# A change to a kernel

A Trainium2 kernel in raw Bass. Each change is traced through the code before it is run; then its result is given, and at the end why.

## The inputs

From the reference program:

~~~python
D_MODEL = 1024
BATCH = 1
SEQ = 1024
DEPTH = 1
DEC_BATCH = 8
DEC_SEQ = 1
PAST_LEN = 1024
PAGE_SIZE = 128
N_ADA = 6
EPS = 1e-6
NEG_INF = -1e30
ROPE_THETA = 500000.0
MLA_HEADS = 8
Q_LORA = 256
KV_LORA = 128
QK_NOPE = 64
QK_ROPE = 32
QK_DIM = QK_NOPE + QK_ROPE
V_HEAD = 64
LAT_DIM = KV_LORA + QK_ROPE
Q_BLOCK = 128
DIL_GROUPS = ((128, 1), (512, 4), (2048, 16))
N_DIL_GROUPS = 3
DIL_HEADS = 4
DIL_HEAD_DIM = 128
ROT_DIM = DIL_HEAD_DIM // 4
PEER_HEADS = 8
N_KEYS = 128
N_EXPERTS = N_KEYS * N_KEYS
PK_DIM = 256
PK_HALF = PK_DIM // 2
PEER_TOPK = 16
PEER_BLOCK = 256
O_KVL = Q_LORA
O_KR = O_KVL + KV_LORA
O_DIL = O_KR + QK_ROPE
O_GATE = O_DIL + 3 * N_DIL_GROUPS * DIL_HEADS * DIL_HEAD_DIM
IN_COLS = O_GATE + 2 * D_MODEL
MLA_OUT = MLA_HEADS * V_HEAD
DIL_OUT = DIL_HEADS * DIL_HEAD_DIM
kernel_name = 'hybrid_mla_dilated_peer_step'
~~~

The reference program's inputs, by name, type and shape:

~~~text
x_prompt: float32 [1, 1024, 1024]
x_sample: float32 [8, 1, 1024]
c_prompt: float32 [1, 1024]
c_sample: float32 [8, 1024]
cache_latent: float32 [1, 80, 128, 160]
state_dil0: float32 [1, 8, 128, 2, 4, 128]
state_dil1: float32 [1, 8, 512, 2, 4, 128]
state_dil2: float32 [1, 8, 1024, 2, 4, 128]
page_table: int32 [8, 8]
norm_mix_g: float32 [1, 1024]
norm_ffn_g: float32 [1, 1024]
w_ada: float32 [1, 1024, 6144]
b_ada: float32 [1, 6144]
w_in: float32 [1, 1024, 7072]
g_q_lora: float32 [1, 256]
g_kv_lora: float32 [1, 128]
w_uq: float32 [1, 256, 8, 96]
w_uk: float32 [1, 128, 8, 64]
w_uv: float32 [1, 128, 8, 64]
g_mla_qn: float32 [1, 96]
g_mla_kn: float32 [1, 96]
g_dil_qn: float32 [1, 128]
g_dil_kn: float32 [1, 128]
w_branch_mla: float32 [1, 512, 1024]
w_branch_dil: float32 [1, 512, 1024]
w_out: float32 [1, 1024, 1024]
w_pq: float32 [1, 1024, 2048]
sub_keys: float32 [1, 8, 2, 128, 128]
expert_u: float32 [1, 16384, 1024]
expert_v: float32 [1, 16384, 1024]
~~~

## The kernel

This version passes the check below. Parts that the changes do not touch are left out, as marked.

~~~python
from contextlib import ExitStack
import concourse.bass as bass
import numpy as np
from concourse import mybir
F32 = mybir.dt.float32
F32R = mybir.dt.float32r
I32 = mybir.dt.int32
U32 = mybir.dt.uint32
ACT = mybir.ActivationFunctionType
ALU = mybir.AluOpType
AX = mybir.AxisListType
P = 128
D = 1024
KD = D // P
NPR = 1024
NSA = 8
TOK = NPR + NSA
GBLK = 64
CH = TOK // 3
NCH = 3
TILES = [(t * P, P) for t in range(NPR // P)] + [(NPR, NSA)]
EPS = 1e-6
NEG = -1e30
THETA = 500000.0
QL, KVL, ROPE, NOPE = 256, 128, 32, 64
QK = NOPE + ROPE
LAT = KVL + ROPE
MH, VH = 8, 64
GROUPS = ((128, 1), (512, 4), (2048, 16))
NG, DH, DE = 3, 4, 128
GW = DH * DE
RH = 16
PAGE, NPAGE, PAST = 128, 8, 1024
PH, NK, TOPK = 8, 128, 16
ADA = 6
MSCALE = QK ** -0.5
DSCALE = DE ** -0.5
# ... lines 38 to 42 left out
        self.sem, self.n, self.off = sem, 0, None
# ... lines 44 to 50 left out
        self.base, self.per = self.n, per
# ... lines 52 to 58 left out
    def take(self, eng, sem, times=1):
# ... lines 60 to 73 left out
    def sem(self, name):
        self.stage_sems.append(self.nc.alloc_semaphore(name))
        return self.stage_sems[-1]
# ... lines 77 to 80 left out
def setup(nc, c, ctx, IN, OUT):
    def sem(name):
        return ctx.enter_context(nc.semaphore(name))
    def sb(name, shape, dt=F32):
        return ctx.enter_context(nc.sbuf_tensor(name, shape, dt))
    c.nc, c.IN, c.OUT = nc, IN, OUT
    c.psum = ctx.enter_context(nc.psum_tensor("banks", [P, 8, 512], F32))
    c.ps = [c.psum[:, i] for i in range(8)]
    c.vstep = Steps(sem("vector_step"))
    c.astep = Steps(sem("scalar_step"))
    c.eps = sb("eps", [P, 1])
    c.mod = sb("mod", [P, ADA, KD, 1 + NSA])
    c.gs = sb("gain_scale", [P, 2, KD, 1 + NSA])
    c.gT = sb("gainsT", [P, 2 * KD + 2 + 1])
    c.dram = {}
    def scratch(name, shape):
        c.dram[name] = nc.dram_tensor(name, shape, F32, kind="Internal").ap()
# ... lines 98 to 103 left out
    c.dram["tail_pick"] = nc.dram_tensor("tail_pick", (NSA, PH * TOPK), U32, kind="Internal").ap()
def right_side(c, ctx, tensors):
    return [ctx.enter_context(c.nc.sbuf_tensor(name, shape, F32, side="right")) for name, shape in tensors.items()]
def same_place(c, ctx, shape, tensors, **side):
    found = []
    for name, dt in tensors[:-1]:
        with c.nc.sbuf_tensor(name, shape, dt, **side) as t:
            found.append(t)
    return found + [ctx.enter_context(c.nc.sbuf_tensor(tensors[-1][0], shape, tensors[-1][1], **side))]
R_KVL, R_QN, R_KN, R_DQ, R_DK = 0, KVL, KVL + QK, KVL + 2 * QK, KVL + 2 * QK + DE
# ... lines 114 to 121 left out
    for k in range(n):
        ins = pe.matmul(bank[:, 0:CH], c.ones[:, :], sq[:, k, :], start=(k == 0), stop=(k == n - 1))
    ins.then_inc(done, 1)
def add_bias(dve, c, first, products):
    tiles = slice(first * KD, (first + 2) * KD)
    c.vstep(dve, dve.tensor_tensor(
        c.mod[:].rearrange("p a k n -> p (a k) n")[:, tiles], products.rearrange("p (m n) -> p m n", n=1 + NSA),
# ... lines 129 to 137 stand in the diff
        sb = lambda name, shape: ctx.enter_context(nc.sbuf_tensor(name, shape, F32))
        cT = sb("cT", [P, KD, 1 + NSA])
# ... lines 140 to 162 stand in the diff
                                 (c.rot, "rot"), (c.masks, "masks"), (c.iota, "iota")):
# ... lines 164 to 249 stand in the diff
    c.vstep(dve, dve.reciprocal(inv, root))
    c.vstep(dve, dve.tensor_tensor(x, x, inv.unsqueeze(2).to_broadcast([n, heads, width]), ALU.mult))
    c.vstep(dve, dve.tensor_tensor(x, x, gain[0:n].unsqueeze(1).to_broadcast([n, heads, width]), ALU.mult))
def rotate(dve, c, out, x, rot, tmp, done=None):
    n, heads = x.shape[0], x.shape[1]
    if len(rot.shape) == 2:
        rot = rot[0:n].unsqueeze(1).to_broadcast([n, heads, 2 * RH])
    cos, sin = rot[:, :, 0:RH], rot[:, :, RH:2 * RH]
    x1, x2 = x[:, :, 0:RH], x[:, :, RH:2 * RH]
# ... lines 259 to 264 left out
    ins = dve.tensor_tensor(out[:, :, RH:2 * RH], t[2], t[3], ALU.add)
# ... lines 266 to 269 left out
def stage_mla_project(c):
    nc, IN, OUT = c.nc, c.IN, c.OUT
    HB = MH // 2
    with ExitStack() as ctx:
        sb = lambda t, shape: ctx.enter_context(nc.sbuf_tensor("mp_" + t, shape, F32))
# ... lines 275 to 280 left out
        sq = [sb(f"sq{i}", [P, 2, CH]) for i in range(2)]
        inv = sb("inv", [P, TOK])
# ... lines 283 to 290 left out
        tmp = sb("tmp", [P, 4, MH, RH])
# ... lines 292 to 296 left out
        A, B, KV, TR, KN, V, X0, X1 = c.ps
# ... lines 298 to 300 left out
        with nc.Block() as block:
            @block.sync
            def _(sp):
                for m in range(2):
                    sp.dma_start(w_q[:, m], IN["w_q"][m]).then_inc(s["w_in"], 16)
                for dst, src in ((w_kv, "w_kv"), (w_uq, "w_uq"), (w_uk, "w_uk"), (w_uv, "w_uv")):
                    sp.dma_start(dst[:], IN[src]).then_inc(s["w_in"], 16)
                for t, (t0, n) in enumerate(TILES):
                    sp.wait_ge(s["lat"], t + 1)
                    dst = OUT["latent_prompt"][t0:t0 + n] if n == P else OUT["latent_sample"]
                    sp.dma_start(dst, lat[t % 2][0:n, :]).then_inc(lat_out[t % 2], 16)
                for i in range(2):
                    sp.wait_ge(lat_out[i], 16 * ((len(TILES) + 1 - i) // 2))
            @block.tensor
            def _(pe):
                tn = Turn()
                pe.wait_ge(s["w_in"], 96)
# ... lines 318 to 323 left out
                for i in range(NCH):
                    tn.take(pe, s["zsq"])
                    if i == 2:
                        pe.wait_ge(s["root"], 1)
# ... lines 328 to 344 left out
                def turn_heads(t, x, mm, copied, fin):
                    n = TILES[t][1]
                    pe.wait_ge(fin, t + 1)
                    for half, bank in ((0, X0), (1, X1)):
# ... lines 349 to 355 left out
                        ins.then_inc(mm, 1)
# ... lines 357 to 373 left out
            def _(act):
                for i in range(NCH):
                    for m in range(2):
                        act.wait_ge(s["zq"], m * NCH + i + 1)
# ... lines 378 to 383 left out
                for i in range(NCH):
                    act.wait_ge(s["zsum"], i + 1)
                    act.activation(inv[:, i * CH:(i + 1) * CH], c.ps[6 + i % 2][:, 0:CH], ACT.Sqrt,
                                   scale=1.0 / QL, bias=c.eps[:]).then_inc(s["root"], 1)
                for t, (t0, n) in enumerate(TILES):
                    if t:
                        act.wait_ge(s["qT_mm"], 2 * t)
                    for half, bank in ((0, A), (1, B)):
# ... lines 392 to 397 left out
                        act.activation(qsq[0:n, hs, :], src, ACT.Square).then_inc(s["q_copy"], 1)
# ... lines 399 to 407 left out
                    act.activation(one[0:n, 1:2], one[0:n, 0:1], ACT.Sqrt, scale=1.0 / KVL,
                                   bias=c.eps[0:n]).then_inc(s["kv_root"], 1)
# ... lines 410 to 481 left out
def stage_attention(c, name, heads, width, QT, KT, V, span, finish, normed):
# ... lines 483 to 486 left out
    HW = heads * width
    turns = []
# ... lines 489 to 493 left out
    with ExitStack() as ctx:
        sb = lambda t, shape: ctx.enter_context(nc.sbuf_tensor(f"{name}_{t}", shape, F32))
# ... lines 496 to 523 left out
        with nc.Block() as block:
# ... lines 525 to 549 left out
            def _(act):
                def exps(u):
# ... lines 552 to 558 left out
                    for j in range(0, w, 512):
                        n = min(512, w - j)
                        acc = ot[:, HW + heads + h:HW + heads + h + 1] if j == 0 else rs[:, 2 + u % 2:3 + u % 2]
                        ins = act.activation(prob[u % 2][:, j:j + n], S[u % 2][j // 512][:, 0:n], ACT.Exp,
                                             bias=ot[:, HW + h:HW + h + 1], accum_out=acc)
# ... lines 564 to 630 left out
            def _(sp):
                finish.sync(sp, o, s)
            @block.gpsimd
            def _(pool):
                finish.gpsimd(pool)
# ... lines 636 to 659 left out
def stage_mla_sample(c):
    nc, IN = c.nc, c.IN
    R = MH * NSA
# ... lines 663 to 665 left out
    with ExitStack() as ctx:
        sb = lambda t, shape, dt=F32: ctx.enter_context(nc.sbuf_tensor("ms_" + t, shape, dt))
        table = sb("page_table", [1, NSA * NPAGE], I32)
        rows = sb("rows", [P, NSA * NPAGE, LAT])
# ... lines 670 to 672 left out
        diag = sb("diag", [R, NSA])
# ... lines 674 to 680 left out
        tmp = sb("tmp", [P, 4, NPAGE, RH])
# ... lines 682 to 686 left out
        sc = sb("scores", [R, PAST + NSA])
# ... lines 688 to 690 left out
        cx = sb("ctx", [P, R])
# ... lines 692 to 697 left out
            def _(sp):
                sp.dma_start(table[:], IN["page_table"]).then_inc(s["table"], 16)
                sp.wait_ge(s["table"], 16)
                for b in range(NSA):
                    with sp.Fori(b * NPAGE, (b + 1) * NPAGE) as i:
                        page = sp.value_load(table[0:1, bass.ds(i, 1)], min_val=0, max_val=IN["cache"].shape[0] - 1)
                        sp.dma_start(rows[:, bass.ds(i, 1), :].rearrange("p o d -> p (o d)"),
                                     IN["cache"][bass.ds(page, 1)].rearrange("o p d -> (o p) d"))\
                          .then_inc(pages_in[b], 16)
# ... lines 707 to 865 left out
def stage_dilated_project(c, g, w, wh, wl, sb):
    nc, IN, OUT = c.nc, c.IN, c.OUT
    NB = len(TILES)
    if True:
        z = [sb(f"z{i}", [P, DH, DE]) for i in range(3)]
        sq = sb("zsq", [P, DH, DE])
        st = [sb(f"zst{i}", [P, 3, DH]) for i in range(2)]
        tmp = sb("ztmp", [P, 4, DH, RH])
        s = {t: c.sem(f"dp{g}_{t}") for t in
             "h_hi h_lo w_hi w_lo mm zcopy zsq ss root fin tr trc vcopy k_out v_out".split()}
        w_in = [c.sem(f"dp{g}_w{i}") for i in range(3)]
# ... lines 877 to 887 left out
        def stored(v):
# ... lines 889 to 905 left out
        with nc.Block() as block:
            @block.gpsimd
            def _(pool):
                for ch in range(1 if g else 0, 3):
                    if ch == 2:
                        pool.wait_ge(s["mm"], NB)
                    pool.dma_start(w[ch % 2][:], IN["w_dil"][ch * NG + g]).then_inc(w_in[ch], 16)
            @block.sync
            def _(sp):
                for v in range(n_norm):
                    lots = z_stores(v)
                    if lots:
                        sp.wait_ge(s["fin"], v + 1)
                    for rows, dst in lots:
                        sp.dma_start(dst, z[v % 3][rows].rearrange("p h d -> p (h d)")).then_inc(k_out[v % 3], 16)
                count = 0
                for b in range(NB):
                    lots = tail_rows(OUT, g, b, 1) if b < NB - 1 else [(slice(0, NSA), OUT[f"dil{g}_sample"][:, 1, :])]
                    if lots:
                        sp.wait_ge(s["vcopy"], b + 1)
                    for rows, dst in lots:
                        src = c.dV[rows, b, :] if b < NB - 1 else c.dvs[:, g, :]
                        sp.dma_start(dst, src).then_inc(s["v_out"], 16)
                        count += 1
                sp.wait_ge(s["v_out"], 16 * count)
                for i in range(3):
                    sp.wait_ge(k_out[i], stored(n_norm - 3 + i))
# ... lines 933 to 962 left out
            def _(act):
# ... lines 964 to 974 left out
                for v, (ch, b) in enumerate(units):
# ... lines 976 to 983 left out
                    else:
# ... lines 985 to 994 left out
                        act.activation(st[v % 2][0:n, 1], st[v % 2][0:n, 0], ACT.Sqrt, scale=1.0 / DE,
                                       bias=c.eps[0:n]).then_inc(s["root"], 1)
# ... lines 997 to 999 left out
            def _(dve):
                tn = Turn()
                low_parts(dve, 0)
                for v in range(n_norm):
                    ch, b = units[v]
                    n = TILES[b][1]
                    if b == NB - 1:
                        low_parts(dve, ch + 1)
                    gain = c.rows[:, R_DQ:R_DQ + DE] if ch == 0 else c.rows[:, R_DK:R_DK + DE]
                    x, t = z[v % 3][0:n], st[v % 2]
                    dve.wait_ge(s["zsq"], v + 1)
                    dve.tensor_reduce(t[0:n, 0], sq[0:n], AX.X, ALU.add).then_inc(s["ss"], 1)
                    normed_rows(dve, c, x, t[0:n, 0], t[0:n, 1], t[0:n, 2], gain, DE, s["root"], tn, None)
                    rotate(dve, c, x[:, :, 0:ROPE], x[:, :, 0:ROPE], c.rot[:, 1 + g, b], tmp, s["fin"])
# ... lines 1014 to 1027 left out
        self.w_in = [c.sem(f"da{g}_w_in{j}") for j in range(4)]
# ... lines 1029 to 1062 left out
def stage_combine_and_sample(c):
    nc, IN = c.nc, c.IN
    W = GW + 2 * DH
    NT = NPR // P
    R = DH * NSA
    KROWS = [128, 128, 64]
    NB = 2
    with ExitStack() as ctx:
        sb = lambda t, shape, dt=F32: ctx.enter_context(nc.sbuf_tensor("cs_" + t, shape, dt))
# ... lines 1072 to 1081 left out
        diag = sb("diag", [R, NSA])
        sc = x[0][0:R, 0, 0:NG * (P + NSA)].rearrange("p (g k) -> p g k", g=NG)
# ... lines 1084 to 1087 left out
        x_in = [c.sem(f"cs_x_in{i}") for i in range(2)]
        kv_in = [c.sem(f"cs_kv_in{i}") for i in range(NB)]
        pairs = [(g, b) for g in range(NG) for b in range(0, NSA, 2)]
        after = {t: [i for i in range(len(pairs)) if i * NT // len(pairs) == t] for t in range(NT)}
        N0, N1, N2, N3, N4 = c.ps[2:7]
        with nc.Block() as block:
            @block.sync
            def _(sp):
                sp.dma_start(diag[:], IN["diag"][0:R]).then_inc(s["mask"], 16)
                for t in range(NT):
                    if t >= 2:
                        sp.wait_ge(s["y"], t - 1)
                    sp.dma_start(x[t % 2][:], c.dram["o_group"][:, t * P:(t + 1) * P, :]
                                 .rearrange("g p w -> p g w")).then_inc(x_in[t % 2], 16)
                    for i in after[t]:
                        g, b = pairs[i]
                        if i >= NB:
                            sp.wait_ge(s["kT"], i - NB + 1)
                            sp.wait_ge(s["vv"], i - NB + 1)
                        n, step = KROWS[g], GROUPS[g][1]
                        src = IN[f"state{g}"][b:b + 2, 0:step * (n - 1) + 1:step, :].rearrange("b p f -> p b f")
                        sp.dma_start(kv[i % NB][0:n], src).then_inc(kv_in[i % NB], 16)
                        q = c.dram["q_dil_sample"][g, b * GW:(b + 2) * GW].unsqueeze(0).to_broadcast([n, 2 * GW])
                        sp.dma_start(qb[i % NB][0:n].rearrange("p b f -> p (b f)"), q).then_inc(kv_in[i % NB], 16)
            @block.gpsimd
            def _(pool):
                pool.memset(sT[:], NEG).then_inc(s["zero"], 1)
            @block.vector
            def _(dve):
                def weights(t):
                    X = x[t % 2]
                    nm, sm = X[:, :, GW:GW + DH], X[:, :, GW + DH:W]
                    dve.wait_ge(x_in[t % 2], 16 * (t // 2 + 1))
# ... lines 1121 to 1146 left out
                def keys(i):
# ... lines 1148 to 1152 left out
                    dve.tensor_reduce(sT[0:n, g, :, b:b + 2], q.rearrange("p b (h e) -> p h b e", e=DE),
                                      AX.X, ALU.add).then_inc(s["kT"], 1)
# ... lines 1155 to 1174 left out
                dve.tensor_scalar(sc, sc, st[:, 2:3], None, ALU.mult).then_inc(s["norm"], 1)
# ... lines 1176 to 1178 left out
            def _(act):
                for t in range(NT):
                    act.wait_ge(s["diff"], t + 1)
                    act.activation(e[:], e[:], ACT.Exp).then_inc(s["exp"], 1)
                    for i in after[t]:
                        g, b = pairs[i]
                        n = KROWS[g]
                        act.wait_ge(kv_in[i % NB], 32 * (i // NB + 1))
                        act.activation(V[g][0:n, b:b + 2, :], kv[i % NB][0:n, :, GW:], ACT.Copy).then_inc(s["vv"], 1)
                    act.wait_ge(s["turn"], t + 1)
                    act.activation(c.o_dilT[:, :, t * P:(t + 1) * P],
                                   c.ps[t % 2][:].rearrange("p (k q) -> p k q", q=P), ACT.Copy).then_inc(s["copy"], 1)
                act.wait_ge(s["nmax"], 1)
                act.activation(sc, sc, ACT.Exp, bias=st[:, 0:1], accum_out=st[:, 1:2]).then_inc(s["s_exp"], 1)
                act.wait_ge(s["pt"], 1)
                act.activation(pT[:], N2[:, 0:NG * R].rearrange("p (g r) -> p g r", r=R), ACT.Copy).then_inc(s["ptc"], 1)
                act.activation(pTn[:], N3[0:NSA, 0:NG * R].rearrange("p (g r) -> p g r", r=R), ACT.Copy)\
                   .then_inc(s["ptc"], 1)
# ... lines 1197 to 1236 left out
def stage_mix(c):
    nc, IN = c.nc, c.IN
    KO = GW // P
    with ExitStack() as ctx:
        sb = lambda t, shape, dt=F32: ctx.enter_context(nc.sbuf_tensor("mx_" + t, shape, dt))
        wb = [sb(f"w_branch{i}", [P, 2 * KO, P]) for i in range(2)]
        wh = [sb(f"w_high{i}", [P, 2 * KD, P], F32R) for i in range(2)]
        w, wl = zip(*(same_place(c, ctx, [P, 2 * KD, P], [(f"mx_w{i}", F32), (f"mx_w_low{i}", F32R)])
                      for i in range(2)))
        y, yl = same_place(c, ctx, [P, KD, TOK], [("mx_y", F32), ("mx_y_low", F32R)])
        x = c.x_mix
        h_parts, y_parts = (c.hh, c.hl), (c.y_high, yl)
# ... lines 1249 to 1255 stand in the diff
        units = [(m, i) for m in range(KD) for i in range(NCH)]
        def used(w_at):
            return slice(0, 2 * KD if w_at < KD else KD)
        def w_high(act, n):
            act.wait_ge(w_in[n % 2], 64 * (n // 2 + 1) if n < KD else 64 * (KD // 2) + 16 * ((n - KD) // 2 + 1))
            act.activation(wh[n % 2][:, used(n)], w[n % 2][:, used(n)], ACT.Copy).then_inc(s["w_hi"], 1)
        def w_low(dve, n):
            dve.wait_ge(s["w_hi"], n + 1)
            low_part(dve, wl[n % 2][:, used(n)], w[n % 2][:, used(n)], wh[n % 2][:, used(n)])\
                .then_inc(s["w_lo"], 1)
        def w_parts(n, k):
            return [wh[n % 2][:, k, :], wl[n % 2][:, k, :]]
        with nc.Block() as block:
            @block.sync
            def _(sp):
                for m in range(KD):
                    if m >= 2:
                        sp.wait_ge(s["mm"], NCH * (m - 1))
                    for dst, src in ((wb[m % 2][:, 0:KO], IN["w_mla"][m]), (wb[m % 2][:, KO:], IN["w_dilb"][m]),
                                     (w[m % 2][:, 0:KD], IN["w_gate"][m]), (w[m % 2][:, KD:], IN["w_gate"][KD + m])):
                        sp.dma_start(dst, src).then_inc(w_in[m % 2], 16)
                for m in range(KD):
                    if m < 2:
                        sp.wait_ge(s["mm"], NCH * (KD - 1 + m))
                    else:
                        sp.wait_ge(s["out_mm"], NCH * (m - 1))
                    sp.dma_start(w[m % 2][:, 0:KD], IN["w_out"][m]).then_inc(w_in[m % 2], 16)
                    if m == 1:
                        for k in range(KD):
                            sp.dma_start(x[:, k], IN["xT"][:, k]).then_inc(x_in[k], 16)
                for m in range(KD):
                    sp.wait_ge(s["out"], NCH * (m + 1))
                    sp.dma_start(c.dram["x1_dram"][:, m], x[:, m]).then_inc(s["stored"], 16)
# ... lines 1289 to 1294 stand in the diff
                        pe.wait_ge(w_in[m % 2], 64 * (m // 2 + 1))
                    if u >= 2:
                        pe.wait_ge(s["y"], u - 1)
                    bank = c.ps[4 * (u % 2):4 * (u % 2) + 4]
                    for n, (src, at) in enumerate(((c.o_mlaT, 0), (c.o_dilT, KO))):
                        for k in range(KO):
                            pe.matmul(bank[2 + n][:, 0:CH], wb[m % 2][:, at + k, :], src[:, k, cols],
                                      start=(k == 0), stop=(k == KO - 1))
                    if i == 0:
                        pe.wait_ge(s["w_lo"], m + 1)
# ... lines 1305 to 1308 left out
                    ins.then_inc(s["mm"], 1)
                pe.wait_ge(s["y"], len(units))
                for u, (m, i) in enumerate(units):
                    if i == 0:
                        pe.wait_ge(s["w_lo"], KD + m + 1)
                    if u >= 4:
                        pe.wait_ge(s["out"], u - 3)
                    for k in range(KD):
                        if u == 0:
                            pe.wait_ge(s["y_lo"], k + 1)
# ... lines 1319 to 1324 stand in the diff
                w_high(act, 1)
                for u, (m, i) in enumerate(units):
                    act.wait_ge(s["mm"], u + 1)
                    if u >= 2:
                        act.wait_ge(s["y"], u - 1)
                    for n in range(2):
                        ins = act.activation(sg[u % 2][:, n], c.ps[4 * (u % 2) + n][:, 0:CH], ACT.Sigmoid)
                    ins.then_inc(s["sig"], 1)
                    if m and i == 1:
                        w_high(act, m + 1)
# ... lines 1335 to 1342 stand in the diff
                w_low(dve, 1)
                for u, (m, i) in enumerate(units):
                    dve.wait_ge(s["sig"], u + 1)
                    for n in range(2):
                        ins = dve.tensor_tensor(t[u % 2][:, n], sg[u % 2][:, n], c.ps[4 * (u % 2) + 2 + n][:, 0:CH],
                                                ALU.mult)
# ... lines 1349 to 1354 left out
                for k in range(KD):
                    dve.wait_ge(s["y_hi"], k + 1)
                    low_part(dve, y_parts[1][:, k], y[:, k], y_parts[0][:, k]).then_inc(s["y_lo"], 1)
                w_low(dve, KD + 1)
                for u, (m, i) in enumerate(units):
                    a, e = i * CH, min((i + 1) * CH, NPR)
                    if i == 0:
                        dve.wait_ge(x_in[m], 16)
                    dve.wait_ge(s["out_mm"], u + 1)
                    ps = c.ps[u % 4]
                    ins = dve.scalar_tensor_tensor(out=x[:, m, a:e], in0=ps[:, 0:e - a], scalar=gate1[:, m, 0:1],
                                                   in1=x[:, m, a:e], op0=ALU.mult, op1=ALU.add)
                    if i == NCH - 1:
                        c.vstep(dve, dve.tensor_tensor(ts[:, m], ps[:, e - a:CH], gate1[:, m, 1:], ALU.mult))
                        ins = dve.tensor_tensor(x[:, m, NPR:TOK], x[:, m, NPR:TOK], ts[:, m], ALU.add)
# ... lines 1370 to 1375 stand in the diff
        self.c, self.order = c, order
        HH = PH // 2
        self.topf = sb("topf", [P, HH, 2, TOPK])
        self.cand = sb("cand", [P, HH, TOPK * TOPK])
        self.rest = sb("cand_rest", [P, HH, TOPK * TOPK])
        self.best = sb("best", [P, PH, TOPK])
# ... lines 1382 to 1444 left out
        ins = dve.tensor_tensor(gate[0:n].rearrange("p (h k) -> p h k", k=TOPK), self.best[0:n],
                                self.st[0:n, 1].unsqueeze(2).to_broadcast([n, PH, TOPK]), ALU.mult)
# ... lines 1447 to 1453 left out
def stage_ffn(c):
    nc, IN, OUT = c.nc, c.IN, c.OUT
# ... lines 1456 to 1459 left out
    CL = (TOK - NE) // 2
    LATE = list(range(EARLY, NT))
# ... lines 1462 to 1465 left out
    G, RB = 2, 5
# ... lines 1467 to 1474 left out
    DB = 3
# ... lines 1476 to 1490 left out
    def quads_at(B):
        return range((B - HOT0) * HOTS, (B - HOT0 + 1) * HOTS) if HOT0 <= B < HOT0 + QUADS // HOTS else ()
    TURNS = [max(dense_at(B) or 0 for B in range(DENSE0, first[n + 1] + OUT_AT + 1)) for n in range(1, TAIL - 1)]
    with ExitStack() as ctx:
        sb = lambda t, shape, dt=F32: ctx.enter_context(nc.sbuf_tensor("ff_" + t, shape, dt))
        pk = Picks(c, ctx, ORDER)
# ... lines 1497 to 1504 stand in the diff
        ts = sb("tail_y", [P, KD, NSA])
        ownerT = sb("ownerT", [P, NSA])
        pick_t = sb("pick_tail", [P, TAILB * G], U32)
        gate_t = sb("gate_tail", [P, TAILB * G])
        room = sb("room", [P, NK * GBLK])
        part = lambda at, n: room[:, at:at + n]
# ... lines 1511 to 1513 left out
        sc = part(4 * D + 4 * CL, len(LATE) * NK).rearrange("p (n e) -> p n e", e=NK)
# ... lines 1515 to 1526 left out
        w_in = [c.sem(f"ff_w_in{i}") for i in range(2)]
# ... lines 1528 to 1530 left out
        s = {n: c.sem("ff_" + n) for n in ("keys_in q_mm q_copy sc_mm sc_copy top small_in x_in stored tail_out tail_in "
# ... lines 1532 to 1543 left out
        def top16(dve, part, tiles, hp):
# ... lines 1545 to 1557 left out
            ins.then_inc(s["top"], 1)
        with nc.Block() as block:
            @block.sync
            def _(sp):
                sp.dma_start(keys, IN["keysT"]).then_inc(s["keys_in"], 16)
                sp.dma_start(ownerT[:], IN["ownerT"]).then_inc(s["small_in"], 16)
                for n in range(2 * HP):
                    if n >= 2:
                        sp.wait_ge(s["q_mm"], n - 1)
                    sp.dma_start(w[n % 2], IN["w_pq"][n % HP]).then_inc(w_in[n % 2], 16)
# ... lines 1568 to 1572 left out
                def load_u(e):
                    if e >= 4:
                        sp.wait_ge(s["s_mm"], e - 3)
                    sp.dma_start(u[e % 4], IN["uT"][e]).then_inc(u_in[e % 4], 16)
                load_u(0)
                load_u(1)
                for e in range(NK):
# ... lines 1580 to 1587 left out
                    sp.dma_start(v[e % 4], IN["v"][e]).then_inc(v_in[e % 4], 16)
            @block.gpsimd
            def _(pool):
                for i in range(2, NS):
# ... lines 1592 to 1594 left out
                    pool.dma_start(c.dram["h_rows"][t0:t0 + n], src[0:n]).then_inc(h_out[i % 2], 16)
                for B, (i, b) in enumerate(batches):
# ... lines 1597 to 1599 left out
                    elif b == 0:
                        pool.wait_ge(pk.done, len(ORDER))
                        pool.dma_start(c.dram["tail_pick"], pk.expert[i % 2][0:NSA]).then_inc(s["tail_out"], 16)
                        pool.dma_start(c.dram["tail_gate"], pk.gate[i % 2][0:NSA]).then_inc(s["tail_out"], 16)
# ... lines 1604 to 1610 left out
                    elif B >= RB:
                        pool.wait_ge(s["sum"], (B - RB - BP + 1) * G)
# ... lines 1613 to 1634 left out
                    if b == 20 and i:
                        pool.dma_start(x1[:], c.dram["x1_dram"][:, :, t0 - P:t0]).then_inc(s["x_in"], 16)
                    if b == 56 and i:
                        pool.wait_ge(s["half"], 2 * i)
                        pool.dma_start(OUT["yT"][:, :, t0 - P:t0], x1[:]).then_inc(s["stored"], 16)
                        pool.wait_ge(s["stored"], 16 * i)
                done = TAIL - 1
                for n, t in enumerate([SPARSE[TAIL - 1], SPARSE[TAIL]] + DENSE):
                    t0, m = TILES[t]
                    pool.dma_start(x1[:, :, 0:m], c.dram["x1_dram"][:, :, t0:t0 + m]).then_inc(s["x_in"], 16)
                    pool.wait_ge(s["half"], 2 * (done + n + 1))
                    pool.dma_start(OUT["yT"][:, :, t0:t0 + m], x1[:, :, 0:m]).then_inc(s["stored"], 16)
                    pool.wait_ge(s["stored"], 16 * (done + n + 1))
            @block.vector
            def _(dve):
# ... lines 1650 to 1657 left out
                for hp in range(HP):
                    dve.wait_ge(s["sc_copy"], hp + 1)
                    for part in range(4):
                        top16(dve, part, range(EARLY), hp)
                        dve.wait_ge(s["top"], hp * 4 + part + 1)
# ... lines 1663 to 1754 left out
            def _(act):
# ... lines 1756 to 1774 left out
                def weights(B):
# ... lines 1776 to 1780 left out
                    for j in range(G):
                        ins = act.activation(a[:, B % RB, j:j + 1], act_of[:, B % RB, j:j + 1], ACT.Copy,
                                             scale=gt[:, b * G + j:b * G + j + 1])
# ... lines 1784 to 1844 left out
                for j, t in enumerate(DENSE):
                    act.wait_ge(s["y_mm"], NK)
                    dst = rows[j][:, 0:D].rearrange("p (a q) -> p a q", a=2)
                    if j == 0:
                        act.wait_ge(s["sum"], (len(batches) - BP) * G)
                    act.activation(dst, Y[j], ACT.Copy).then_inc(s["d_out"], 1)
            @block.tensor
            def _(pe):
# ... lines 1853 to 1862 left out
                def queries(n, first, width, chunks):
                    pe.wait_ge(w_in[n % 2], 16 * (n // 2 + 1))
# ... lines 1865 to 1872 left out
                def turn_out(n, t):
# ... lines 1874 to 1876 left out
                    elif n < TAIL:
                        pe.wait_ge(s["sum"], (first[n + 1] - BP) * G)
                    elif n == TAIL:
                        pe.wait_ge(s["sum"], (len(batches) - BP) * G)
                        pe.wait_ge(s["small_in"], 16)
# ... lines 1882 to 1914 left out
                def late_queries(hp, k):
                    n = HP + hp
                    if k == 0:
                        pe.wait_ge(w_in[n % 2], 16 * (n // 2 + 1))
# ... lines 1919 to 1945 left out
                for B, (i, b) in enumerate(batches[0:BP]):
# ... lines 1947 to 1956 left out
                    pe.wait_ge(s["diag"], B + 1)
# ... lines 1958 to 1996 left out
def build_program(nc, IN, OUT, upto=99, dbg=None):
    with ExitStack() as ctx:
        c = Core()
        setup(nc, c, ctx, IN, OUT)
        late = ctx.enter_context(ExitStack())
        c.ident, c.ones, c.iota = right_side(c, late, dict(ident=[P, P], ones=[P, P], iota=[P, NK]))
        with ExitStack() as outs, ExitStack() as early:
            c.silu_c, c.b_adaT, c.rows, c.rot, c.masks, c.QTs, c.KTs, c.lat_s = right_side(c, early, dict(
                silu_c=[P, KD, 1 + NSA], b_adaT=[P, ADA * KD], rows=[P, ROWG], rot=[P, NG + 1, len(TILES), 2 * RH], masks=[P, 3, P],
# ... lines 2006 to 2014 stand in the diff
                c.Vm = mla.enter_context(nc.sbuf_tensor("Vm", [P, NPR // P, MH * VH], F32))
                stage_mla_project(c)
                c.end_stage()
                stage_attention(c, "ma", MH, VH, c.QT, c.KT, c.Vm, lambda b: (0, b + 1, b, c.masks[:, 1, :]),
                                TurnOutput(c, c.o_mlaT), True)
# ... lines 2020 to 2028 stand in the diff
            with ExitStack() as work:
                wsb = lambda t, shape, dt=F32: work.enter_context(nc.sbuf_tensor("d_" + t, shape, dt))
                c.dQ, c.dK = (wsb(t, [P, DH, NPR]) for t in ("Q", "K"))
                c.dV = wsb("V", [P, NPR // P, GW])
                w, wl = zip(*(same_place(c, work, [P, KD, GW], [(f"d_w{i}", F32), (f"d_w_low{i}", F32R)])
                              for i in range(2)))
                wh = wsb("w_high", [P, KD, GW], F32R)
                for g in range(NG):
                    with ExitStack() as one:
                        stage_dilated_project(c, g, w, wh, wl, lambda t, shape: one.enter_context(
                            nc.sbuf_tensor(f"d{g}_{t}", shape, F32)))
                    stage_attention(c, f"da{g}", DH, DE, c.dQ, c.dK, c.dV, lambda b: dilated_span(c, g, b),
                                    StoreOutput(c, g, w), False)
                    c.end_stage()
            c.o_dilT = outs.enter_context(nc.sbuf_tensor("o_dilT", [P, GW // P, TOK], F32))
            stage_combine_and_sample(c)
            c.end_stage()
            if upto == 5:
# ... lines 2047 to 2060 stand in the diff
    with nc.Block() as block:
        @block.sync
        def _(sp):
            for i, (dst, src) in enumerate(dbg(c)):
                sp.dma_start(dst, src).then_inc(s, 16)
                sp.wait_ge(s, 16 * i + 16)
def feature_tiles(a, inner):
    r, n = a.shape
    return np.ascontiguousarray(a.reshape(r // P, P, n // inner, inner).transpose(2, 1, 0, 3))
def angles(pos, half):
    inv = (np.float32(THETA) ** (-np.arange(half, dtype=np.float32) / np.float32(half))).astype(np.float32)
# ... lines 2072 to 2074 left out
for _g, (_w, _) in enumerate(GROUPS):
    OUTS[f"dil{_g}_prompt"] = (min(_w, NPR), 2, GW)
    OUTS[f"dil{_g}_sample"] = (NSA, 2, GW)
def lay_out(x):
# ... lines 2079 to 2085 left out
    out["w_ada"] = feature_tiles(w["w_ada"], P)
# ... lines 2087 to 2093 left out
    w_in = w["w_in"]
# ... lines 2095 to 2134 left out
def kernel(**inputs):
# ... lines 2136 to 2139 left out
    IN = {k: nc.dram_tensor("in_" + k, v.shape, mybir.dt.from_np(v.dtype), kind="ExternalInput").ap()
          for k, v in arrays.items()}
    OUT = {k: nc.dram_tensor("out_" + k, shape, F32, kind="ExternalOutput").ap() for k, shape in OUTS.items()}
# ... lines 2143 to 2150 left out
~~~

## The check

Each version is built for the chip and then run in the instruction-level simulator with its race detector on. The run must end, and the outputs must be finite and agree with the reference within bounds. A version can fail by a data race, a semaphore race, a deadlock, NaN or inf, wrong values, a read of memory that it has not written, or a refusal by the build. The simulator fills memory that was never written with NaN and refuses most reads of bytes that still belong to an earlier tile.

## Change 1, to the kernel above

~~~diff
--- before.py
+++ after.py
@@ -129,9 +129,9 @@
         c.b_adaT[:, tiles].unsqueeze(2).to_broadcast([P, 2 * KD, 1 + NSA]), ALU.add))
 def gain_scale(dve, c, n):
     g = c.gT[:, n * KD:(n + 1) * KD].unsqueeze(2).to_broadcast([P, KD, 1 + NSA])
-    dve.scalar_tensor_tensor(out=c.gs[:, n], in0=c.mod[:, 3 * n + 1], scalar=1.0,
-                             in1=g, op0=ALU.add, op1=ALU.mult)
-def stage_ada(c):
+    return dve.scalar_tensor_tensor(out=c.gs[:, n], in0=c.mod[:, 3 * n + 1], scalar=1.0,
+                                    in1=g, op0=ALU.add, op1=ALU.mult)
+def stage_ada_and_norm(c):
     nc, IN = c.nc, c.IN
     SL = 4
     with ExitStack() as ctx:
@@ -140,23 +140,31 @@
         sig = sb("sigmoid_c", [P, KD, 1 + NSA])
         sc, bT = c.silu_c, c.b_adaT
         w = [sb(f"w_ada{j}", [P, KD, P]) for j in range(SL)]
+        x = sb("norm_x", [P, KD, TOK])
+        sq = [sb(f"norm_sq{i}", [P, TOK]) for i in range(2)]
+        root = sb("norm_root", [P, TOK])
+        inv = sb("norm_inv", [P, TOK])
+        xn = sb("norm_scaled", [P, KD, TOK])
         w_in = [c.sem(f"ada_w_in{j}") for j in range(SL)]
+        x_in = [c.sem(f"norm_x_in{k}") for k in range(KD)]
         c_in, small_in, silu, mm = c.sem("ada_c_in"), c.sem("ada_small_in"), c.sem("ada_silu"), c.sem("ada_mm")
         sig_done, ones_done = c.sem("ada_sig"), c.sem("ada_ones")
+        s = {t: c.sem("norm_" + t) for t in ("sq", "sum", "root", "inv", "xn", "gains")}
         NOW = 2 * KD
         out = c.ps[0][:, 0:NOW * (1 + NSA)]
-        turns = NOW // SL
+        gs, sh = c.gs[:, 0], c.mod[:, 0]
         with nc.Block() as block:
             @block.sync
             def _(sp):
                 sp.dma_start(cT[:], IN["cT"]).then_inc(c_in, 16)
-                for j in range(SL):
-                    sp.dma_start(w[j][:], IN["w_ada"][j]).then_inc(w_in[j], 16)
-                with sp.Fori(1, turns) as i:
-                    for j in range(SL):
-                        sp.wait_ge(mm, (i - 1) * SL + j + 1)
-                        sp.dma_start(w[j][:], IN["w_ada"][bass.ds(i * SL + j, 1)]
-                                     .rearrange("o p k n -> (o p) k n")).then_inc(w_in[j], 16)
+                for n in range(NOW):
+                    if n >= SL:
+                        sp.wait_ge(mm, n - SL + 1)
+                    sp.dma_start(w[n % SL][:], IN["w_ada"][n]).then_inc(w_in[n % SL], 16)
+            @block.gpsimd
+            def _(pool):
+                for k in range(KD):
+                    pool.dma_start(x[:, k], IN["xT"][:, k]).then_inc(x_in[k], 16)
             @block.scalar
             def _(act):
                 for dst, src in ((bT, "b_adaT"), (c.gT, "gainsT"), (c.rows, "row_gains"), (c.ident, "ident"),
@@ -164,86 +172,63 @@
                     act.dma_start(dst[:], IN[src]).then_inc(small_in, 16)
                 act.wait_ge(c_in, 16)
                 act.activation(sig[:], cT[:], ACT.Sigmoid).then_inc(sig_done, 1)
+                for k in range(KD):
+                    act.wait_ge(x_in[k], 16)
+                    if k >= 2:
+                        act.wait_ge(s["sum"], k - 1)
+                    act.activation(sq[k % 2][:], x[:, k], ACT.Square).then_inc(s["sq"], 1)
+                act.wait_ge(s["sum"], KD)
+                act.wait_ge(ones_done, 2)
+                for i in range(NCH):
+                    act.activation(root[:, i * CH:(i + 1) * CH], c.ps[1 + i][:, 0:CH], ACT.Sqrt,
+                                   scale=1.0 / D, bias=c.eps[:]).then_inc(s["root"], 1)
+                act.wait_ge(s["gains"], 1)
+                for k in range(KD):
+                    act.wait_ge(s["xn"], k + 1)
+                    act.activation(c.hT[:, k, 0:NPR], xn[:, k, 0:NPR], ACT.Identity, scale=gs[:, k, 0:1], bias=sh[:, k, 0:1])
             @block.vector
             def _(dve):
                 dve.memset(c.ones[:], 1.0).then_inc(ones_done, 1)
                 dve.memset(c.eps[:], EPS).then_inc(ones_done, 1)
                 dve.wait_ge(sig_done, 1)
                 dve.tensor_tensor(sc[:], sig[:], cT[:], ALU.mult).then_inc(silu, 1)
-                dve.wait_ge(mm, NOW)
-                dve.wait_ge(small_in, 112)
-                add_bias(dve, c, 0, out)
-                for r, w, scale in ((R_QN, QK, MSCALE), (R_DQ, DE, DSCALE)):
-                    dve.tensor_scalar(c.rows[:, r:r + w], c.rows[:, r:r + w], scale, None, ALU.mult)
-                gain_scale(dve, c, 0)
-            @block.tensor
-            def _(pe):
-                pe.wait_ge(silu, 1)
-                with pe.Fori(0, turns) as i:
-                    for j in range(SL):
-                        pe.wait_ge(w_in[j], i * 16 + 16)
-                        for k in range(KD):
-                            ins = pe.matmul(out[:, bass.ds((i * SL + j) * (1 + NSA), 1 + NSA)], w[j][:, k, :],
-                                            sc[:, k, :], start=(k == 0), stop=(k == KD - 1))
-                        ins.then_inc(mm, 1)
-def stage_norm(c, name, src, n, into=None):
-    nc = c.nc
-    with ExitStack() as ctx:
-        sb = lambda t, shape: ctx.enter_context(nc.sbuf_tensor(f"{name}_{t}", shape, F32))
-        x = into or sb("x", [P, KD, TOK])
-        sq = [sb(f"sq{i}", [P, TOK]) for i in range(2)]
-        root = sb("root", [P, TOK])
-        inv = sb("inv", [P, TOK])
-        tmp = sb("tmp", [P, KD, TOK])
-        s = {t: c.sem(f"{name}_{t}") for t in ("sq", "sum", "root", "inv", "xn", "h", "h_sample")}
-        x_in = [c.sem(f"{name}_x_in{k}") for k in range(KD)]
-        gs, sh = c.gs[:, n], c.mod[:, 3 * n]
-        h = into or c.hT
-        with nc.Block() as block:
-            @block.sync
-            def _(sp):
-                for k in range(KD):
-                    sp.dma_start(x[:, k], src[:, k]).then_inc(x_in[k], 16)
-            @block.scalar
-            def _(act):
-                for k in range(KD):
-                    act.wait_ge(x_in[k], 16)
-                    if k >= 2:
-                        act.wait_ge(s["sum"], k - 1)
-                    act.activation(sq[k % 2][:], x[:, k], ACT.Square).then_inc(s["sq"], 1)
-                act.wait_ge(s["sum"], KD)
-                for i in range(NCH):
-                    act.activation(root[:, i * CH:(i + 1) * CH], c.ps[i][:, 0:CH], ACT.Sqrt,
-                                   scale=1.0 / D, bias=c.eps[:]).then_inc(s["root"], 1)
-                act.wait_ge(s["h_sample"], 1)
-                for k in range(KD):
-                    act.wait_ge(s["xn"], k + 1)
-                    act.activation(h[:, k, 0:NPR], tmp[:, k, 0:NPR], ACT.Identity,
-                                   scale=gs[:, k, 0:1], bias=sh[:, k, 0:1]).then_inc(s["h"], 1)
-            @block.tensor
-            def _(pe):
-                for k in range(KD):
-                    pe.wait_ge(s["sq"], k + 1)
-                    for i in range(NCH):
-                        ins = pe.matmul(c.ps[i][:, 0:CH], c.ones[:, :], sq[k % 2][:, i * CH:(i + 1) * CH],
-                                        start=(k == 0), stop=(k == KD - 1))
-                    ins.then_inc(s["sum"], 1)
-            @block.vector
-            def _(dve):
-                for k in range(KD):
-                    dve.wait_ge(x_in[k], 16)
                 for i in range(NCH):
                     dve.wait_ge(s["root"], i + 1)
                     ins = dve.reciprocal(inv[:, i * CH:(i + 1) * CH], root[:, i * CH:(i + 1) * CH])
                 ins.then_inc(s["inv"], 1)
                 dve.wait_ge(s["inv"], 1)
-                ts = tmp[:, :, NPR:TOK]
-                c.vstep(dve, dve.tensor_tensor(ts, x[:, :, NPR:TOK], inv[:, NPR:TOK].unsqueeze(1)
-                                               .to_broadcast([P, KD, NSA]), ALU.mult))
+                for k in range(KD):
+                    dve.wait_ge(x_in[k], 16)
+                    dve.tensor_tensor(xn[:, k], x[:, k], inv[:], ALU.mult).then_inc(s["xn"], 1)
+                dve.wait_ge(mm, NOW)
+                dve.wait_ge(small_in, 112)
+                add_bias(dve, c, 0, out)
+                for r, width, scale in ((R_QN, QK, MSCALE), (R_DQ, DE, DSCALE)):
+                    dve.tensor_scalar(c.rows[:, r:r + width], c.rows[:, r:r + width], scale, None, ALU.mult)
+                gain_scale(dve, c, 0).then_inc(s["gains"], 1)
+                dve.wait_ge(s["gains"], 1)
+                dve.wait_ge(s["xn"], KD)
+                ts = xn[:, :, NPR:TOK]
                 c.vstep(dve, dve.tensor_tensor(ts, ts, gs[:, :, 1:], ALU.mult))
-                dve.tensor_tensor(h[:, :, NPR:TOK], ts, sh[:, :, 1:], ALU.add).then_inc(s["h_sample"], 1)
-                for k in range(KD):
-                    dve.tensor_tensor(tmp[:, k, 0:NPR], x[:, k, 0:NPR], inv[:, 0:NPR], ALU.mult).then_inc(s["xn"], 1)
+                dve.tensor_tensor(c.hT[:, :, NPR:TOK], ts, sh[:, :, 1:], ALU.add)
+            @block.tensor
+            def _(pe):
+                def squares_sum(k):
+                    pe.wait_ge(s["sq"], k + 1)
+                    pe.wait_ge(ones_done, 1)
+                    for i in range(NCH):
+                        ins = pe.matmul(c.ps[1 + i][:, 0:CH], c.ones[:, :], sq[k % 2][:, i * CH:(i + 1) * CH],
+                                        start=(k == 0), stop=(k == KD - 1))
+                    ins.then_inc(s["sum"], 1)
+                pe.wait_ge(silu, 1)
+                for n in range(NOW):
+                    pe.wait_ge(w_in[n % SL], 16 * (n // SL + 1))
+                    for k in range(KD):
+                        ins = pe.matmul(out[:, n * (1 + NSA):(n + 1) * (1 + NSA)], w[n % SL][:, k, :],
+                                        sc[:, k, :], start=(k == 0), stop=(k == KD - 1))
+                    ins.then_inc(mm, 1)
+                    if 4 <= n < 4 + KD:
+                        squares_sum(n - 4)
 def normed_rows(dve, c, x, ss, root, inv, gain, width, sqrt_done, tn, ss_done):
     n, heads = x.shape[0], x.shape[1]
     tn.take(dve, sqrt_done)
@@ -1249,7 +1234,10 @@
         sg = [sb(f"sig{i}", [P, 2, CH]) for i in range(2)]
         t = [sb(f"t{i}", [P, 2, CH]) for i in range(2)]
         ts = sb("ts", [P, KD, NSA])
-        s = {n: c.sem("mx_" + n) for n in "w_hi w_lo mm sig y y_hi y_lo out_mm out stored".split()}
+        s = {n: c.sem("mx_" + n) for n in ("w_hi w_lo mm sig y y_hi y_lo out_mm out stored "
+                                           "sq sum root inv xn h_sample").split()}
+        sq, root, inv = [c.o_mlaT[:, i] for i in range(2)], c.o_mlaT[:, 2], c.o_mlaT[:, 3]
+        xn, gs, sh = c.x_normed, c.gs[:, 1], c.mod[:, 3]
         w_in = [c.sem(f"mx_w_in{i}") for i in range(2)]
         x_in = [c.sem(f"mx_x_in{m}") for m in range(KD)]
         gate1 = c.mod[:, 2]
@@ -1289,6 +1277,12 @@
                 sp.wait_ge(s["stored"], 16 * KD)
             @block.tensor
             def _(pe):
+                def squares_sum(k):
+                    pe.wait_ge(s["sq"], k + 1)
+                    for n in range(NCH):
+                        ins = pe.matmul(c.ps[4 + n][:, 0:CH], c.ones[:, :], sq[k % 2][:, n * CH:(n + 1) * CH],
+                                        start=(k == 0), stop=(k == KD - 1))
+                    ins.then_inc(s["sum"], 1)
                 for u, (m, i) in enumerate(units):
                     cols = slice(i * CH, (i + 1) * CH)
                     if i == 0:
@@ -1319,6 +1313,9 @@
                         ins = product3(pe, c.ps[u % 4][:, 0:CH], w_parts(KD + m, k),
                                        [a[:, k, i * CH:(i + 1) * CH] for a in y_parts], k == 0, k == KD - 1)
                     ins.then_inc(s["out_mm"], 1)
+                    if i == NCH - 1 and m:
+                        squares_sum(m - 1)
+                squares_sum(KD - 1)
             @block.scalar
             def _(act):
                 w_high(act, 0)
@@ -1335,8 +1332,22 @@
                 act.wait_ge(s["y"], len(units))
                 for k in range(KD):
                     act.activation(y_parts[0][:, k], y[:, k], ACT.Copy).then_inc(s["y_hi"], 1)
-                for n in range(KD + 1, 2 * KD):
-                    w_high(act, n)
+                w_high(act, KD + 1)
+                for m in range(KD):
+                    if m + 2 < KD:
+                        w_high(act, KD + m + 2)
+                    act.wait_ge(s["out"], NCH * (m + 1))
+                    if m >= 2:
+                        act.wait_ge(s["sum"], m - 1)
+                    act.activation(sq[m % 2], x[:, m], ACT.Square).then_inc(s["sq"], 1)
+                act.wait_ge(s["sum"], KD)
+                for n in range(NCH):
+                    act.activation(root[:, n * CH:(n + 1) * CH], c.ps[4 + n][:, 0:CH], ACT.Sqrt,
+                                   scale=1.0 / D, bias=c.eps[:]).then_inc(s["root"], 1)
+                act.wait_ge(s["stored"], 16 * KD)
+                for k in range(KD):
+                    act.wait_ge(s["xn"], k + 1)
+                    act.activation(x[:, k, 0:NPR], xn[:, k, 0:NPR], ACT.Identity, scale=gs[:, k, 0:1], bias=sh[:, k, 0:1])
             @block.vector
             def _(dve):
                 w_low(dve, 0)
@@ -1370,6 +1381,17 @@
                     ins.then_inc(s["out"], 1)
                     if m and i == 1 and m + 1 < KD:
                         w_low(dve, KD + m + 1)
+                for n in range(NCH):
+                    dve.wait_ge(s["root"], n + 1)
+                    ins = dve.reciprocal(inv[:, n * CH:(n + 1) * CH], root[:, n * CH:(n + 1) * CH])
+                ins.then_inc(s["inv"], 1)
+                dve.wait_ge(s["inv"], 1)
+                for k in range(KD):
+                    dve.tensor_tensor(xn[:, k], x[:, k], inv, ALU.mult).then_inc(s["xn"], 1)
+                dve.wait_ge(s["xn"], KD)
+                dve.wait_ge(s["stored"], 16 * KD)
+                c.vstep(dve, dve.tensor_tensor(xn[:, :, NPR:TOK], xn[:, :, NPR:TOK], gs[:, :, 1:], ALU.mult))
+                dve.tensor_tensor(x[:, :, NPR:TOK], xn[:, :, NPR:TOK], sh[:, :, 1:], ALU.add)
 class Picks:
     def __init__(self, c, ctx, order):
         sb = lambda t, shape, dt=F32: ctx.enter_context(c.nc.sbuf_tensor("pk_" + t, shape, dt))
@@ -1497,8 +1519,8 @@
         rows = [sb(f"rows{i}", [P, 2 * D]) for i in range(RS)]
         h_row = [sb(f"h_row{i}", [P, D]) for i in range(2)]
         acc = [sb(f"acc{i}", [P, D]) for i in range(2)]
-        x1 = sb("x1", [P, KD, P])
-        diag = sb("diag", [P, DB, G, P])
+        x1 = c.spare[:, DB * G * P:DB * G * P + D].rearrange("p (k n) -> p k n", n=P)
+        diag = c.spare[:, 0:DB * G * P].rearrange("p (b j e) -> p b j e", j=G, e=P)
         dots = sb("dots", [P, RB, G])
         act_of = sb("gelu", [P, RB, G])
         a = sb("a", [P, RB, G])
@@ -2006,9 +2028,12 @@
                 QTs=[QK, MH, NSA], KTs=[QK, MH, NSA], lat_s=[NSA, LAT]))
             c.hT_life = early.enter_context(ExitStack())
             c.hT, = right_side(c, c.hT_life, dict(hT=[P, KD, TOK]))
-            c.o_mlaT = outs.enter_context(nc.sbuf_tensor("o_mlaT", [P, MH * VH // P, TOK], F32))
-            stage_ada(c)
-            stage_norm(c, "norm1", IN["xT"], 0)
+            TOPS, KO = len(TILES) * PH * 2 * TOPK, MH * VH // P
+            place = ctx.enter_context(nc.sbuf_tensor("o_mla_tops", [P, KO * TOK], F32))
+            c.o_mlaT = place[:].rearrange("p (k n) -> p k n", n=TOK)
+            c.top = place[:, 0:TOPS].rearrange("p (t h a k) -> p t h a k", h=PH, a=2, k=TOPK)
+            c.spare = place[:, TOPS:KO * TOK]
+            stage_ada_and_norm(c)
             with ExitStack() as mla:
                 c.QT = mla.enter_context(nc.sbuf_tensor("QT", [QK, MH, NPR], F32))
                 c.KT = mla.enter_context(nc.sbuf_tensor("KT", [QK, MH, NPR], F32))
@@ -2020,9 +2045,10 @@
                 c.end_stage()
             stage_mla_sample(c)
             c.end_stage()
-            c.hh, c.x_mix = same_place(c, outs, [P, KD, TOK], [("h1_high", F32R), ("mx_x", F32)])
+            c.hh, c.x_mix = same_place(c, ctx, [P, KD, TOK], [("h1_high", F32R), ("mx_x", F32)])
             c.hT_life.close()
-            c.hl, c.y_high = same_place(c, c.hT_life, [P, KD, TOK], [("h1_low", F32R), ("mx_y_high", F32R)], side="right")
+            c.hl, c.y_high, c.x_normed = same_place(c, c.hT_life, [P, KD, TOK], [("h1_low", F32R), ("mx_y_high", F32R),
+                                                                                 ("mx_x_normed", F32)], side="right")
             dsb = lambda t, shape: outs.enter_context(nc.sbuf_tensor("d_" + t, shape, F32))
             c.dqs, c.dks = (dsb(t, [P, NG, DH, NSA]) for t in ("qs", "ks"))
             c.dvs = dsb("vs", [NSA, NG, GW])
@@ -2047,14 +2073,9 @@
                 dump(nc, c, dbg)
                 return
             stage_mix(c)
-        c.h2, c.top = (ctx.enter_context(nc.sbuf_tensor(n, shape, F32)) for n, shape in
-                       (("h2", [P, KD, TOK]), ("top", [P, len(TILES), PH, 2, TOPK])))
+        c.h2 = c.x_mix
         c.topi = ctx.enter_context(nc.sbuf_tensor("topi", [P, len(TILES), PH, 2, TOPK], U32))
-        stage_norm(c, "norm2", c.dram["x1_dram"], 1, c.h2)
         c.end_stage()
-        if upto == 6:
-            dump(nc, c, dbg)
-            return
         stage_ffn(c)
 def dump(nc, c, dbg):
     s = c.sem("dbg")
~~~

### Trace

1. Hunks in order.
 - `gain_scale` now returns its instruction, and `stage_ada` becomes `stage_ada_and_norm`.
 - That stage gains x, xn (33,024 B each), sq, root, inv, semaphores x_in[8] and norm_*, and banks 1 to 3. Its `Fori` loops are unrolled, and xT is loaded from gpsimd.
 - `stage_norm` is removed.
 - `stage_mix` gains six semaphores. sq, root and inv lie in `c.o_mlaT`, xn in `c.x_normed`, and `squares_sum` uses banks 4 to 6. ACT and DVE get norm tails that write x in place.
 - `stage_ffn` takes x1 and diag from `c.spare`.
 - `build_program` makes `place` hold o_mlaT, then top and spare. x_mix moves to `ctx` and becomes h2. A third right-side alias, `mx_x_normed`, is added, and norm2 is dropped.

2. Ada weights. Sync loads n=0..3 at once; n=4 waits mm 1, n=15 waits mm 12. PE waits `16 * (n // SL + 1)`: n=0 needs 16 on w_in[0], n=4 needs 32, n=15 needs 64 on w_in[3]. Each reload is issued only after the matmul that waited for the previous load of that slot, so one DMA per semaphore is in flight. That half is sound.

3. Could the square sums stall PE? squares_sum(0) follows n=4 and squares_sum(7) follows n=11. ACT square k waits x_in[k] and, for k>=2, sum k-1. Trip k=0: no sum wait. k=2: sum 1, from squares_sum(0). k=7: sum 6, from squares_sum(5). In squares_sum(k) PE needs sq k+1 and ones_done 1. ACT waits before that only for cT. DVE's first wait, sig_done, is ACT's, and silu then frees PE. There is no cycle.

4. Are ones and eps written first? `pe.wait_ge(ones_done, 1)` needs the first memset. Both increments come from one strict FIFO engine, so the ones memset gives the 1. ACT waits 2 before using `c.eps`.

5. PSUM in ada. Bank 0 holds 16*9=144 columns; banks 1 to 3 take 344 each. The Trainium skill's PSUM page says `first_mm` clears the whole bank on the written quadrants, so two groups open at once in the same bank and quadrant, both with `first_mm`, would break. The three sums stay open across n=4..11, but each has its own bank, and the modulation groups in bank 0 finish one at a time. ACT reads banks 1 to 3 after sum 8, while PE may still write bank 0: different banks. DVE reads bank 0 after mm 16.

6. DVE tail. Reciprocals wait root 1..3, then inv is awaited, then xn k is written. `add_bias` follows mm 16 and small_in 112 (seven DMAs). Could ACT read gs or sh early? It waits `s["gains"]`, incremented by `gain_scale`, which follows `add_bias` on DVE; `add_bias` goes through vstep. ACT also waits xn k+1. DVE's in-place scaling of `ts` waits xn 8 and touches columns 1024..1031; ACT reads 0..1023. The hT halves are disjoint too.

7. The final hT writes carry no increment. In the old text the last `gain_scale` of `stage_ada` had none either, and the next block's ACT read gs. That shows the block boundary orders such reads; the lines of Block are not printed. All of the stage's tensors were used inside that block.

8. Ada space: about 33+33+8.3+8.3+16.4 KB for the stage, hT 33 KB, place 16.5 KB, and the small constants well under 20 KB: far below 208 KiB.

9. Mix, phase two: does o_mlaT still have readers when sq is written? Its readers are the branch matmuls, before `pe.wait_ge(s["y"], len(units))`. ACT's first Square waits out 3, which follows out_mm, which PE emits after them, and matmuls complete in program order. Closed for sq, root and inv alike.

10. Banks 4 to 6: their earlier readers are sigmoid (4, 5) and DVE's products (6, 7). PE waits y=24 before phase two. Output units use `c.ps[u % 4]`, banks 0 to 3, so no `first_mm` clears a sum, and DVE reads 0 to 3 while PE adds into 4 to 6.

11. Deadlock among four queues in phase two.
 - ACT has done w_high 0..8 and then 9. At m=0: w_high(10) needs w_out[2], which sync loads after out_mm 3. PE gives this at u=2 without any square. Then out 3, square 0.
 - PE u=3 waits w_lo 10, given by DVE's w_low(9), needing w_hi 10: present. After u=5 it waits sq 1: reachable.
 - u=6 waits w_lo 11: DVE's w_low(10) at u=4, needing w_hi 11, issued by ACT before square 0. Fine.
 - ACT m=2: w_high(12) needs out_mm 9, emitted at u=8 before squares_sum(1). Then out 9 and sum 1, which follows u=5.
 - ACT m=5: w_high(15) needs out_mm 18. PE reaches u=17 after squares_sum(3), needing sq 4 from m=3, already passed by ACT.
 - Last: m=7 waits out 24 and sum 6, and PE's final `squares_sum(KD - 1)` waits sq 8. DVE needs only out_mm and w_hi. No cycle.

12. Does w_high(10) overwrite wh[0] too early? Its w_in wait implies the load issued after out_mm 3, hence after unit m=0's reads.

13. Does Square read a complete x[:, m]? Units i=0,1 increment out on the update; at i=2 the increment sits on the sample add, behind the main update on the FIFO engine, with a vstep between. Yes.

14. xn aliases y_high and hl. DVE writes xn after root, root after sum 8, and that follows every output matmul, the last readers of y_high; hl's readers are in phase one. All xn bytes are written before ACT reads them, under xn k+1.

15. x in place: the stores of x1 read x. ACT waits stored 128, the full total of eight DMAs, and xn k+1, so both the store and DVE's read of x[:, k] are over. DVE's sample write waits stored and xn 8. Column ranges are disjoint. `gs[:, 1]` and `mod[:, 3]` were read by norm2 right after mix; their writers are in left-out lines, and nothing printed in mix writes them.

16. FFN offsets: TOPS=9*8*2*16=2304 of 4128, leaving spare 1824. diag takes 3*2*128=768 and x1 1024, ending at 1792. The views rebuild the old shapes. o_mlaT is dead by then. Memory: h2 becomes x_mix at equal size, and 9216+4096+3072=16,384 B becomes 16,512 B, growth of 128 B; the total cannot be formed.

17. Allocation order: place enters `ctx` before anything left-sided of `outs`; x_mix enters `ctx` after the mla stack closes, before dqs. Closing `outs` frees only later tensors. The right side reopens hT_life as before.

18. Weighing: no fault was met. The riskiest access is ACT overwriting x while it is being stored and normalised, closed by `act.wait_ge(s["stored"], 16 * KD)` with `act.wait_ge(s["xn"], k + 1)`. The remaining doubt is the 128 B growth in FFN and the unseen writers of gs. The forecast is a pass.

Verdict before the run: it passes the check (chance of passing: 87 in 100).

### Result

The version passed the check. It also gave the right result on a Trainium2 chip.

## Why change 1 passed

A near version was refused by the build:

~~~text
AssertionError: ran out of SBUF while allocating tensor d0_ztmp (dt.float32[128, 4, 4, 16]); need 1024B, have 784B (base=183920, top=184704)
  line 2164, in kernel: build_program(nc, IN, OUT)
  line 2065, in build_program: stage_dilated_project(c, g, w, wh, wl, lambda t, shape: one.enter_context(
  line 858, in stage_dilated_project: tmp = sb("ztmp", [P, 4, DH, RH])
  line 2065, in <lambda>: stage_dilated_project(c, g, w, wh, wl, lambda t, shape: one.enter_context(
~~~

From that version to this one:

~~~diff
--- before.py
+++ after.py
@@ -1520,6 +1520,6 @@
         h_row = [sb(f"h_row{i}", [P, D]) for i in range(2)]
         acc = [sb(f"acc{i}", [P, D]) for i in range(2)]
-        x1 = sb("x1", [P, KD, P])
-        diag = sb("diag", [P, DB, G, P])
+        x1 = c.spare[:, DB * G * P:DB * G * P + D].rearrange("p (k n) -> p k n", n=P)
+        diag = c.spare[:, 0:DB * G * P].rearrange("p (b j e) -> p b j e", j=G, e=P)
         dots = sb("dots", [P, RB, G])
         act_of = sb("gelu", [P, RB, G])
@@ -2029,10 +2029,9 @@
             c.hT_life = early.enter_context(ExitStack())
             c.hT, = right_side(c, c.hT_life, dict(hT=[P, KD, TOK]))
-            TOPS = len(TILES) * PH * 2 * TOPK
-            tops_i, tops = same_place(c, ctx, [P, 2 * TOPS], [("tops_index", U32), ("tops", F32)])
-            in_tile = lambda t: t.rearrange("p (t h a k) -> p t h a k", h=PH, a=2, k=TOPK)
-            c.top, c.topi = in_tile(tops[:, 0:TOPS]), in_tile(tops_i[:, TOPS:2 * TOPS])
-            KO = MH * VH // P
-            c.o_mlaT = tops[:, 0:KO * TOK].rearrange("p (k n) -> p k n", n=TOK)
+            TOPS, KO = len(TILES) * PH * 2 * TOPK, MH * VH // P
+            place = ctx.enter_context(nc.sbuf_tensor("o_mla_tops", [P, KO * TOK], F32))
+            c.o_mlaT = place[:].rearrange("p (k n) -> p k n", n=TOK)
+            c.top = place[:, 0:TOPS].rearrange("p (t h a k) -> p t h a k", h=PH, a=2, k=TOPK)
+            c.spare = place[:, TOPS:KO * TOK]
             stage_ada_and_norm(c)
             with ExitStack() as mla:
@@ -2076,4 +2075,5 @@
             stage_mix(c)
         c.h2 = c.x_mix
+        c.topi = ctx.enter_context(nc.sbuf_tensor("topi", [P, len(TILES), PH, 2, TOPK], U32))
         c.end_stage()
         stage_ffn(c)
~~~

The tight place is the dilated stage, and the size of the tensor that lives beneath it decides. `place = ctx.enter_context(nc.sbuf_tensor("o_mla_tops", [P, KO * TOK], F32))` holds 4 × 1032 × 4 = 16,512 B per partition, exactly what the old `o_mlaT` took. `x_mix` keeps its 33,024 B, and the third right-side alias adds no bytes, so that stage carries nothing more than in the passing kernel.

The near version sized the tensor `[P, 2 * TOPS]` with TOPS = 9 × 8 × 2 × 16 = 2304: 18,432 B, that is 1,920 B more, because the index half was reserved there long before `stage_ffn`. Its message gives base 183920 and top 184704, 784 B, while `d0_ztmp` needs 1,024 B: 240 B short. Taking 1,920 B back leaves 2,704 B at that point.

The index tensor `c.topi` is now allocated after `stage_mix(c)`, once `outs` and `early` have closed. The `top` view (2304 elements) fits inside the 4128 of `place`. The rule comes from the message: left and right allocations live together may not meet. On the data side the in-place write of x stays guarded by `act.wait_ge(s["stored"], 16 * KD)`.

The trace in hindsight. Step 16 carried the needed sizes and named the FFN growth of 128 B correctly, but neither it nor step 8 added up the dilated stage, where the near version broke. Step 18's remaining doubts are FFN space and the unseen writers of gs; the passing run closes both for this build.

Step 11 is false in "DVE needs only out_mm and w_hi": it also waits `dve.wait_ge(x_in[m], 16)`, fed after mm 24, so no cycle follows. Its other counts recompute.

Step 7's "That shows the block boundary orders such reads" does not follow: in the old text ACT read gs only after `act.wait_ge(s["h_sample"], 1)`, an increment that the in-order DVE gives behind that `gain_scale`. The order across the boundary therefore rests on the Block's left-out lines, and step 14 rests on left-out readers of hl.

To carry over. When a buffer is merged or given a longer life to serve a later stage, compare the bytes live in every stage between its allocation and that use with the earlier kernel, not only in the stage that gains; here 1,920 B more broke an intermediate stage.
